# A change to a kernel

A Trainium2 kernel in raw Bass. Each change is traced through the code before it is run; then its result is given, and at the end why.

## The inputs

From the reference program:

~~~python
D_MODEL = 2048
BATCH = 1
SEQ = 256
DEPTH = 1
N_META = 16
GRID_W = 64
C_HY = 1024
HY_ORDER = 2
HY_EMB = 33
HY_HID = 64
SHORT_K = 3
C_FN = 1024
FN_GROUPS = 4
C_NA = 1024
NA_HEADS = 16
NA_HEAD_DIM = C_NA // NA_HEADS
NA_KH_MAX = 8
NA_KW = 16
NA_QB = 16
NA_KU = 32
N_BRANCH = 3
EPS = 1e-6
NEG_INF = -1e30
SPLIT_SIZES = ((HY_ORDER + 1) * C_HY, C_HY, C_FN, C_FN, 3 * C_NA, C_NA, N_BRANCH * D_MODEL)
N_IN = sum(SPLIT_SIZES)
kernel_name = 'hybrid_hyena_fnet_natten_encoder'
_drawn_inputs = setup_inputs
def setup_inputs(seed: int = 0) -> dict:
    key = jax.random.key(seed)
    ks = jax.random.split(key, 24)
    def nrm(k, shape, std):
        return std * jax.random.normal(k, shape, jnp.float32)
    L = SEQ + N_META
    decay0 = jnp.linspace(math.log(1e-2) / 1.5, math.log(1e-2) / 0.3, C_HY, dtype=jnp.float32)
    return {
        'x': nrm(ks[0], (BATCH, SEQ, D_MODEL), 1.0),
        'meta_tokens': nrm(ks[1], (N_META, D_MODEL), 1.0),
        'norm_g': 1.0 + nrm(ks[2], (DEPTH, D_MODEL), 0.02),
        'w_in': nrm(ks[3], (DEPTH, D_MODEL, N_IN), D_MODEL ** -0.5),
        'hy_conv_w': nrm(ks[4], (DEPTH, SHORT_K, (HY_ORDER + 1) * C_HY), SHORT_K ** -0.5),
        'hy_conv_b': nrm(ks[5], (DEPTH, (HY_ORDER + 1) * C_HY), 0.02),
        'hy_flt_w1': nrm(ks[6], (DEPTH, HY_EMB, HY_HID), HY_EMB ** -0.5),
        'hy_flt_b1': nrm(ks[7], (DEPTH, HY_HID), 0.1),
        'hy_flt_w2': nrm(ks[8], (DEPTH, HY_HID, HY_HID), HY_HID ** -0.5),
        'hy_flt_b2': nrm(ks[9], (DEPTH, HY_HID), 0.1),
        'hy_flt_w3': nrm(ks[10], (DEPTH, HY_HID, HY_HID), HY_HID ** -0.5),
        'hy_flt_b3': nrm(ks[11], (DEPTH, HY_HID), 0.1),
        'hy_flt_w4': nrm(ks[12], (DEPTH, HY_HID, HY_ORDER * 2 * C_HY), 0.5 * L ** -0.5),
        'hy_flt_freq': 1.0 + nrm(ks[13], (DEPTH, HY_HID), 0.1),
        'hy_decay': jnp.broadcast_to(decay0, (DEPTH, HY_ORDER, 2, C_HY)) + nrm(ks[14], (DEPTH, HY_ORDER, 2, C_HY), 0.1),
        'hy_skip': nrm(ks[15], (DEPTH, HY_ORDER, C_HY), 0.5),
        'na_rpb': nrm(ks[16], (DEPTH, NA_HEADS, 2 * NA_KH_MAX - 1, 2 * NA_KW - 1), 0.1),
        'na_meta_bias': nrm(ks[17], (DEPTH, NA_HEADS, N_META), 0.1),
        'w_branch_a': nrm(ks[18], (DEPTH, C_HY, D_MODEL), C_HY ** -0.5),
        'w_branch_b': nrm(ks[19], (DEPTH, C_FN, D_MODEL), C_FN ** -0.5),
        'w_branch_c': nrm(ks[20], (DEPTH, C_NA, D_MODEL), C_NA ** -0.5),
        'w_out': nrm(ks[21], (DEPTH, D_MODEL, D_MODEL), D_MODEL ** -0.5),
        'final_g': 1.0 + nrm(ks[22], (D_MODEL,), 0.02),
    }
def setup_inputs(seed=0):
    import zlib
    import numpy as np
    out = dict(_drawn_inputs(seed))
    spreads = {}
    factors = {'norm_g': 4.802,
     'hy_conv_b': 3.776,
     'na_rpb': 50.936,
     'na_meta_bias': 173.157,
     'final_g': 22.656}
    for name, (base, spread) in spreads.items():
        noise = np.random.default_rng([zlib.crc32(name.encode()), seed]).standard_normal(out[name].shape)
        drawn = base * np.exp(spread * noise) if base else spread * noise
        out[name] = jnp.asarray(drawn.astype(out[name].dtype))
    for name, factor in factors.items():
        out[name] = (out[name] * factor).astype(out[name].dtype)
    return out
~~~

## The kernel

This version passes the check below. Parts that the changes do not touch are left out, as marked.

~~~python
from contextlib import ExitStack
import math
import numpy as np
import concourse.bass as bass
from concourse import mybir
F32 = mybir.dt.float32
F32R = mybir.dt.float32r
ALU = mybir.AluOpType
ACT = mybir.ActivationFunctionType
D = 2048
L = 272
NM = 16
NG = L - NM
C = 1024
CC = 256
CH = C // CC
KT = D // 128
# ... lines 18 to 21 left out
HC = HEADS // CH
RPB_R, RPB_C = 15, 31
HID, EMB = 64, 33
FFT_N = 2 * L
HL = L // 2
TOK = [(NM, 128), (NM + 128, 128), (0, NM)]
BLOCKS = [("u", 0, L), ("q", 6 * C, NG), ("k", 7 * C, L), ("v", 8 * C, L), ("x1", C, L), ("x2", 2 * C, NG + 2),
# ... lines 29 to 31 left out
EARLY = 4
W2 = CH * S1
WB = 2 * CC
# ... lines 35 to 38 left out
FK = CC // 2 + 1
STACK = 64 + NM
# ... lines 41 to 43 left out
TWO_PI = 2.0 * math.pi
MAGIC = 1.5 * 2.0 ** 23
BT = NM + 6 * GRID_W + NM
RPB_W = 5 * RPB_C + GRID_W
CLAMP = 3.1415925
# ... lines 49 to 57 left out
    before = 2 + c * NBLK + BLOCK_AT[name] + 1
# ... lines 59 to 78 left out
    return np.concatenate([hi, under], axis=1), lo
# ... lines 80 to 84 left out
    half = (pos[:HL, None] + 0.5) * om[None, :]
# ... lines 86 to 96 left out
    filt = two_parts(np.concatenate([cosk[te, first], sink[te, first], cosk[to, first], sink[to, first],
                                     cosk[te, extra], sink[te, extra], cosk[to, extra], sink[to, extra]], axis=1),
                     np.concatenate([cosk[tr, first] * is_even, sink[tr, first] * is_even,
                                     cosk[tr, first] * (1.0 - is_even), sink[tr, first] * (1.0 - is_even),
                                     cosk[tr, extra], sink[tr, extra]], axis=1))
    hi, lo = filt
    more = [part[:, 512 + 2 * NM * tt:512 + 2 * NM * tt + 2 * NM] for tt in range(2) for part in (hi, lo)]
    filt = np.concatenate([hi[:, 0:512]] + more + [hi[:, 512 + 4 * NM:]], axis=1), lo[:, 0:512]
# ... lines 105 to 129 left out
    seen = (col[None, :] >= cs[:, None]) & (col[None, :] < cs[:, None] + KW)
    mask = np.where(seen, 0.0, -1e30).astype(f32)
    mask = mask[::-1]
    return tables, np.ascontiguousarray(z[FPOS].T), negt, np.concatenate([mask, mask]), np.eye(128, dtype=f32)
def build(nc, x, meta, w_stream, filt_in, sym_in, fch_in, ftok_in, net_in, negt_in, mask_in, ident_in, params_in, w4,
          decay, rpb, mbias, final_g, out):
    y_dram = nc.dram_tensor("branch_y", [3, 128, 2 * CH, NG], F32, kind="Internal").ap()
    at = [(nc.sbuf_base + 63) // 64 * 64]
    def place(name, shape, dt=F32):
        t = nc.alloc_sbuf_tensor_at(name, shape, dt, offset=at[0])
        at[0] += (4 * int(np.prod(shape[1:])) + 63) // 64 * 64
        assert at[0] <= nc.sbuf_usable_end, (name, at[0])
        return t
    params = place("params", [128, 128])
    ident = place("ident", [128, 128])
    negt = place("negt", [128, 3])
    mask = place("mask", [128, GRID_W])
    stat = place("stat", [128, 16])
    raw_at = at[0]
    raw = place("raw", [128, 4, 8 * CC])
    at[0] = raw_at
    w_lo = place("w_lo", [128, 4, 2, 4 * CC], F32R)
    xn_at = at[0]
    xn_hi = place("xn_hi", [128, KT, L], F32R)
    xn_lo = place("xn_lo", [128, KT, L], F32R)
    w_hi = place("w_hi", [128, 2, 2, 4 * CC], F32R)
# ... lines 156 to 160 left out
    hid_s = place("hid_s", [128, L], F32R)
# ... lines 162 to 167 left out
    at[0] = w4_at
# ... lines 169 to 186 left out
    at[0] = attn_at
# ... lines 188 to 190 left out
    at[0] = attn_end
# ... lines 192 to 195 left out
    at[0] = x2_at
    sd = place("sd", [128, 2, CC])
    at[0] = x2_end
# ... lines 199 to 203 left out
    at[0] = fold_at
    v = place("v", [128, 2, L])
    at[0] = fold_end
# ... lines 207 to 215 left out
    at[0] = qk_at
# ... lines 217 to 223 left out
    at[0] = qk_end
    u = place("u", [128, 2, L])
    prod = place("prod", [128, 3, 2, CC])
# ... lines 227 to 236 stand in the diff
    m_lo = place("m_lo", [128, KT, NG], F32R)
    m_end = at[0]
    at[0] = mix_at
    y_raw = place("y_raw", [128, 3, 2 * CH * NG])
    at[0] = m_end
# ... lines 242 to 247 left out
    at[0] = xn_at
    xg_lo = place("xg_lo", [128, KT, NG], F32R)
    at[0] = xn_at
    h = place("h", [128, 2, D])
    fg = place("fg", [128, D])
    at[0] = m_end
# ... lines 254 to 257 left out
    with ExitStack() as ctx:
        ps = ctx.enter_context(nc.psum_tensor("ps", [128, 8, 512], F32))
        def sem(name):
            return ctx.enter_context(nc.semaphore(name))
        w_landed = [sem(f"w_landed{i}") for i in range(4)]
        hi_done = sem("hi_done")
        lo_done = sem("lo_done")
        half_used = sem("half_used")
        out_mm = sem("out_mm")
        mt_mm = sem("mt_mm")
# ... lines 268 to 273 stand in the diff
        mask_landed = sem("mask_landed")
        w4_landed = sem("w4_landed")
        dec_landed = sem("dec_landed")
        hid_hi = sem("hid_hi")
        hid_done = sem("hid_done")
        w4hi_done = sem("w4hi_done")
        w4lo_done = sem("w4lo_done")
        mlp_mm = sem("mlp_mm")
        mlp_red = sem("mlp_red")
        mlp_sin = sem("mlp_sin")
# ... lines 284 to 291 left out
        xt_lo = sem("xt_lo")
# ... lines 293 to 362 left out
        zeroed = sem("zeroed")
        dve_link = sem("dve_link")
        block = ctx.enter_context(nc.Block())
# ... lines 366 to 377 stand in the diff
                sp.wait_ge(half_used, 2 * (w - 3))
                sp.dma_start(raw[:, w % 4, :], w_stream[w]).then_inc(w_landed[w % 4], 16)
            sp.wait_ge(f_done, 1)
            sp.dma_start(out[0:128, :], hg[:, 0, :]).then_inc(out_written, 16)
            sp.wait_ge(f_done, 2)
            sp.dma_start(out[128:256, 0:D // 2], hg[:, 1, 0:D // 2]).then_inc(out_written, 16)
            sp.wait_ge(out_written, 48)
        @block.gpsimd
        def _(pool):
# ... lines 387 to 392 stand in the diff
                    pool.wait_ge(env_done, 3 * g)
                for rows in (slice(0, HID), slice(HID, 2 * HID)):
                    pool.dma_start(w4s[rows, :, :].rearrange("p d n -> p (d n)"), w4[g]).then_inc(w4_landed, 16)
                pool.dma_start(absd[:, :, :].rearrange("p d n -> p (d n)"),
                               decay[g].partition_broadcast(128)).then_inc(dec_landed, 16)
            for stacked in (sd_rest[0:STACK, :, :].rearrange("p d n -> p (d n)"), uT_hi[0:STACK, 2, :],
                            vT_rest[0:STACK, :], pT_rest[0:STACK, :]):
                nc.gpsimd.memset(stacked.bitcast(F32), 0.0).then_inc(zeroed, 1)
            def load_table(name, table, hi, lo, n):
                pool.dma_start(hi, table[:, 0:n]).then_inc(table_landed[name], 16)
                pool.dma_start(lo, table[:, n:]).then_inc(table_landed[name], 16)
            pool.wait_ge(x_landed[1], 16)
# ... lines 405 to 419 left out
            def make_bias(c):
# ... lines 421 to 427 left out
                for lo in (0, NM + 6 * GRID_W):
                    last = nc.gpsimd.tensor_copy(bias_t[:, :, lo:lo + NM], meta_t[:, :].rearrange("p (h m) -> p h m", h=HC))
# ... lines 430 to 461 left out
            pool.wait_ge(half_used, 2 * W3)
# ... lines 463 to 473 left out
        def _(pe):
            mm = nc.tensor.matmul
            def three(out_ap, a_hi, a_lo, b_hi, b_lo, first, last, skip=False):
                mm(out_ap, a_hi, b_hi, start=first, stop=False)
                mm(out_ap, a_hi, b_lo, start=False, stop=False)
                return mm(out_ap, a_lo, b_hi, start=False, stop=last)
            def stacked(out_ap, a, b, first, last):
# ... lines 481 to 491 stand in the diff
                    if k >= 4:
# ... lines 493 to 501 stand in the diff
                bank = 6 + (tt == 1)
                if tt == 0:
                    pe.wait_ge(w4lo_done, g + 1)
# ... lines 505 to 516 left out
            def filter_xy(g):
                pe.wait_ge(sdlo_done, 3 * g + 2)
                pe.wait_ge(h4_read, 3 * g + 3)
                for ri in range(2):
                    into = [ps[:, 7 - tt, CC * ri:CC * ri + CC] for tt in range(2)]
                    for tt in range(2):
                        col = 256 * tt + 128 * ri
                        three(into[tt], filt_hi[:, col:col + 128], filt_lo[:, col:col + 128], sd_hi[:, tt, ri, :],
                              sd_lo[:, tt, ri, :], True, False)
                    if ri == 0:
                        pe.wait_ge(sdlo_done, 3 * g + 3)
                    for tt in range(2):
                        col = FSTACK + 256 * tt + 128 * ri
                        last = stacked(into[tt], filt_hi[0:STACK, col:col + 128], sd_rest[0:STACK, ri, :], False, True)
                        if ri == 1:
                            last.then_inc((kx_mm, ky_mm)[tt], 1)
            def filter_f(g):
                bank = 7
                pe.wait_ge(kx_evac, g + 1)
                for ri in range(2):
                    out_ap, wide_ap = (ps[0:n, bank, CC * ri:CC * ri + CC] for n in (NM, 3 * NM))
                    col, step = 512 + NM * ri, 4 * NM
                    mm(wide_ap, filt_hi[:, col:col + 3 * NM], sd_hi[:, 0, ri, :], start=True, stop=False)
                    mm(out_ap, filt_hi[:, col:col + NM], sd_lo[:, 0, ri, :], start=False, stop=False)
                    stacked(out_ap, filt_hi[0:STACK, FSTACK + col:FSTACK + col + NM], sd_rest[0:STACK, ri, :], False, False)
                    col += step
# ... lines 543 to 571 stand in the diff
                        dst = ps[:, bank, CC * t + 128 * i:CC * t + 128 * i + 128] if t < 2 else \
                            ps[0:n, bank + 1, 128 * i:128 * i + 128]
                        last = nc.tensor.transpose(dst, src[:, i, p:p + n], ident[:, :])
                last.then_inc(t_mm, 1)
            def forward(f, bank):
                fp, fn = TOK[f]
                for ri in range(2):
                    out_ap = ps[0:fn, bank, CC * ri:CC * ri + CC]
# ... lines 580 to 582 left out
                    last = stacked(out_ap, sym_hi[0:STACK, rest:rest + fn], uT_hi[0:STACK, 2, :], False, True)
                last.then_inc(fwd_mm, 1)
            def inverse():
                for i in range(2):
                    for ri in range(2):
# ... lines 588 to 593 left out
                        last = stacked(out_ap, y_hi[0:STACK, 2, ri, 128 * i:128 * i + 128], sym_hi[0:STACK, back:back + HL],
                                       False, True)
                last.then_inc(inv_mm, 1)
            def scores(hh):
                for a in range(2):
# ... lines 599 to 601 left out
                    last = mm(ps[:, 6 + a, 0:L], q_both, k_lo[:, hh, ks], start=False, stop=True)
# ... lines 603 to 620 left out
            def fnet_channels(t, bank):
                p, n = TOK[t]
                cols = (slice(0, FK + 1), slice(FK - 1, 2 * FK), slice(0, 2 * FK))[t]
                for i in range(2):
                    last = three(ps[0:n, bank, cols], fi_hi[:, i, p:p + n], fi_lo[:, i, p:p + n], fch_hi[:, i, cols],
                                 fch_lo[:, i, cols], i == 0, i == 1)
                last.then_inc(n1_mm, 1)
            def fnet_tokens():
                for i in range(2):
                    out_ap = ps[:, 4, NG * i:NG * i + NG]
                    for ri in range(2):
# ... lines 632 to 635 left out
                        last = stacked(out_ap, p2_hi[0:STACK, 2, k0:k0 + 128], ftok_hi[0:STACK, 3 + tab, :], False, ri == 1)
                last.then_inc(n2_mm, 1)
            def wide_slab(w, pair, a_hi, a_lo, k0, count, p0):
                for kh in range(2):
                    pe.wait_ge(lo_done, 2 * w + kh + 1)
                    for tt in range(2):
                        toks = slice(p0 + 128 * tt, p0 + 128 * tt + 128)
                        for kk in range(2):
                            k = k0 + 2 * kh + kk
                            cols = slice(WB * kk, WB * kk + WB)
                            last = three(ps[:, pair + tt, :], a_hi[:, k, toks], a_lo[:, k, toks], w_hi[:, w % 2, kh, cols],
                                         w_lo[:, w % 4, kh, cols], k == 0, k == count - 1)
                        if tt == 0 and w >= W3 and k == count - 1:
# ... lines 649 to 677 stand in the diff
                    if t % 2 == 0:
                        pe.wait_ge(proj_read, 1 + c * NBLK + t // 2 - (c == LAST and name == "fgate"))
# ... lines 680 to 685 stand in the diff
                        if c == 0:
                            pe.wait_ge(zeroed, 5)
                            pe.wait_ge(n1_lo, 1)
                            fnet_channels(2, 4)
                        filter_f(2 * c)
                    if t == 1:
                        if c == 0:
                            pe.wait_ge(table_landed["ftok"], 32)
# ... lines 694 to 844 left out
        def _(act):
            A = nc.scalar.activation
            def split(w, part):
                act.wait_ge(w_landed[w % 4], (w // 4 + 1) * 16)
                if w > 1:
                    act.wait_ge(half_used, 2 * (w - 2) + part + 1)
                A(w_hi[:, w % 2, part, :], raw[:, w % 4, 1024 * part:1024 * part + 1024], ACT.Copy).then_inc(hi_done, 1)
            def split_both(w):
                for part in range(2):
                    split(w, part)
            def square(t):
                n = TOK[t][1]
                act.wait_ge(x_landed[t], 16)
                if t < 2:
                    act.wait_ge(x_sq, t + 1)
                A(ps[0:n, 4:8, :].rearrange("p a n -> p (a n)"), xin[0:n, t, :], ACT.Square,
                  accum_out=stat[0:n, t:t + 1]).then_inc(x_sq, 1)
            def deviation(t, squares_):
                n = TOK[t][1]
                act.wait_ge(x_sq, squares_)
                A(stat[0:n, 8 + t:9 + t], stat[0:n, t:t + 1], ACT.Sqrt, scale=1.0 / D, bias=stat[0:n, 11:12]).then_inc(x_std, 1)
            def sine(layer):
                act.wait_ge(mlp_red, layer + 1)
                A(hid[:, :], red[:, 0, :], ACT.Sin).then_inc(mlp_sin, 1)
            def turned_high(ks):
                for k in ks:
# ... lines 871 to 891 stand in the diff
                act.wait_ge(dec_landed, 16 * g + 16)
                A(absd[:, :, :], absd[:, :, :], ACT.Abs).then_inc(dec_abs, 1)
# ... lines 894 to 899 stand in the diff
                    act.wait_ge(h4_read, m - 1)
                A(envel[0:n, m % 2, :, :], absd[0:n, :, :], ACT.Exp, scale=negt[0:n, tt:tt + 1]).then_inc(env_done, 1)
            def sd_high(g, tt):
                n = TOK[tt][1]
                act.wait_ge(sd_done, 3 * g + tt + 1)
                if tt < 2:
                    ins = A(sd_hi[:, tt, :, :], sd[:, :, :], ACT.Copy)
                else:
                    A(sd_rest[0:n, :, :], sd[0:n, :, :], ACT.Copy)
                    ins = A(sd_rest[32:32 + n, :, :], sd[0:n, :, :], ACT.Copy)
                ins.then_inc(sdhi_done, 1)
            def keep_x(g):
# ... lines 912 to 915 left out
                A(kspec[:, o_, 0, :, :].rearrange("p r n -> p (r n)"), ps[:, 7, :], ACT.Copy).then_inc(kx_evac, 1)
            def keep_f(g):
                act.wait_ge(kf_mm, g + 1)
                if g > 1:
# ... lines 920 to 937 stand in the diff
                    if at_ == (1, 0):
                        keep_f(2 * c)
                    if at_ == (1, 1):
                        envelope(a, 0)
                        envelope(a, 1)
                    if at_ == (2, 0):
                        sd_high(a, 0)
                        envelope(a, 2)
                    if at_ == (3, 0):
                        sd_high(a, 1)
                    if at_ == (3, 1):
                        sd_high(a, 2)
                    if at_ == (4, 2):
                        keep_x(a)
                if c + 1 < CH:
                    b = 2 * c + 2
                    if at_ == (15, 1):
                        weights4(b)
                    if at_ == (16, 1):
                        envelope(b, 0)
                        envelope(b, 1)
                    if at_ == (17, 0):
                        sd_high(b, 0)
                        envelope(b, 2)
                    if at_ == (18, 0):
                        sd_high(b, 1)
                    if at_ == (18, 1):
                        sd_high(b, 2)
            def evac(c, name, b):
                bank = bank_of(c, b)
# ... lines 968 to 970 left out
                if name in ("u", "x1", "x2"):
                    dst = {"u": u, "x1": x1, "x2": x2}[name]
                    t0 = {"u": 0, "x1": 8, "x2": 16}[name]
                    p0 = L - BLOCKS[b][2]
# ... lines 975 to 1023 left out
            def spectra(c, fs, order):
                for f in fs:
                    n = TOK[f][1]
                    act.wait_ge(y_full, c * 6 + (3 * order + f + 1))
                    ins = A(y_hi[0:n, f, :, :], prod[0:n, 2, :, :], ACT.Copy)
                    if f == 2:
                        ins = A(y_hi[32:32 + n, f, :, :], prod[0:n, 2, :, :], ACT.Copy)
                    ins.then_inc(yhi_done, 1)
            def soft(c, hh):
                act.wait_ge(smax_done, c * HC + hh + 1)
                for a in range(2):
                    ins = A(sco[:, a, :], sco[:, a, :], ACT.Exp, bias=stat[:, 2 + a:3 + a], accum_out=stat[:, 4 + a:5 + a])
                ins.then_inc(exp_done, 1)
            def split_branch(b):
                act.wait_ge(y_landed[b], 16)
                A(yb_hi[:, b, :, :].rearrange("p k n -> p (k n)"), y_raw[:, PLACE[b], :], ACT.Copy).then_inc(bhi_done, 1)
            def gated(j, b):
                m = 3 * j + b
                act.wait_ge(half_used, 2 * (W2 + S2 * j + 6 * b + 4))
# ... lines 1043 to 1048 left out
            def channels_high(f, second):
                if not second:
                    for r in range(2):
                        half = slice(FK * r, FK * r + FK)
                        act.wait_ge(n1_mm, f * 3 + r + 1)
                        A(p2_hi[:, r, half], ps[:, 4 + r, half], ACT.Copy).then_inc(n1_hi, 1)
                else:
                    act.wait_ge(n1_mm, f * 3 + 3)
# ... lines 1057 to 1074 stand in the diff
                    split(slab_of(c, t) + 2, 0)
                    filter_step(c, t, 1)
                    split(slab_of(c, t) + 2, 1)
                    filter_step(c, t, 2)
                    if t in (3, 11):
                        turned(c * 3 + (1 if t == 3 else 3), t_hi, uT_hi[:, 0:2, :], uT_hi[:, 2, :], 4, t_mm)
                    if t % 2 and BLOCKS[t // 2][0] != "v" and (c < LAST or t not in (15, 19)):
                        evac(c, BLOCKS[t // 2][0], t // 2)
# ... lines 1083 to 1143 left out
            A(hg[:, 1, D // 2:], hg[:, 1, D // 2:], ACT.Copy, scale=stat[:, 7:8]).then_inc(f1_done, 1)
            act.wait_ge(f1_done, 1)
            act.dma_start(out[128:256, D // 2:], hg[:, 1, D // 2:]).then_inc(out_written, 16)
        @block.vector
        def _(dve):
            V = nc.vector
            def lo_part(dst, src, hi):
                return V.tensor_tensor(dst, src, hi.bitcast(F32), ALU.subtract)
            def split(w, part):
                dve.wait_ge(hi_done, 2 * w + part + 1)
                lo_part(w_lo[:, w % 4, part, :], raw[:, w % 4, 1024 * part:1024 * part + 1024],
                        w_hi[:, w % 2, part, :]).then_inc(lo_done, 1)
            def split_both(w):
                for part in range(2):
                    split(w, part)
            class turn:
                n = 0
            def link(ins):
# ... lines 1162 to 1180 stand in the diff
                V.reciprocal(stat[0:n, 12 + t:13 + t], stat[0:n, 8 + t:9 + t]).then_inc(x_rstd, 1)
                dve.wait_ge(x_rstd, nth)
            def turned_low(ks):
                for k in ks:
                    dve.wait_ge(xt_hi, k + 1)
                    V.scalar_tensor_tensor(xn_lo[:, k, :], ps[:, 4 + k % 4, 0:L], params[:, NGC + k:NGC + k + 1],
                                           xn_hi[:, k, :].bitcast(F32), ALU.mult, ALU.subtract).then_inc(xt_lo, 1)
            def weights4_low(g):
# ... lines 1189 to 1198 stand in the diff
            deviation(1, 3)
# ... lines 1200 to 1217 stand in the diff
                dve.wait_ge(env_done, m + 1)
                if tt == 0:
                    link(V.memset(env[0:1, 1, :], 0.0))
                dve.wait_ge(h4_mm, m + 1)
                V.tensor_tensor(hm[0:n, :, :].rearrange("p d n -> p (d n)"), ps[0:n, 6 + (tt == 1), :],
                                env.rearrange("p d n -> p (d n)"), ALU.mult).then_inc(h4_read, 1)
                dve.wait_ge(h4_read, m + 1)
                if m:
                    dve.wait_ge(sdlo_done, m)
                V.tensor_tensor(sd[0:n, 0, :], hm[0:n, 0, :], hm[0:n, 1, :], ALU.add)
                V.tensor_tensor(sd[0:n, 1, :], hm[0:n, 0, :], hm[0:n, 1, :], ALU.subtract).then_inc(sd_done, 1)
            def sd_low(g, tt):
                n, m = TOK[tt][1], 3 * g + tt
                dve.wait_ge(sdhi_done, m + 1)
                if tt < 2:
                    lo_part(sd_lo[:, tt, :, :], sd[:, :, :], sd_hi[:, tt, :, :]).then_inc(sdlo_done, 1)
                else:
                    lo_part(sd_rest[64:64 + n, :, :], sd[0:n, :, :], sd_rest[0:n, :, :]).then_inc(sdlo_done, 1)
            def sum_f(g):
                dve.wait_ge(kf_half, g + 1)
                rows = kspec[0:NM, g % 2, 2, :, :].rearrange("p r n -> p (r n)")
                V.tensor_tensor(rows, rows, ps[0:NM, 7, :], ALU.add).then_inc(kf_evac, 1)
            def both_bins(g):
                o_ = g % 2
                dve.wait_ge(kx_evac, g + 1)
                dve.wait_ge(ky_mm, g + 1)
                even, mirrored = (kspec[:, o_, f, :, :].rearrange("p r n -> p (r n)") for f in range(2))
# ... lines 1245 to 1251 stand in the diff
                    a = 2 * c + 1
                    if at_ == (0, 1):
                        both_bins(2 * c)
                    if at_ == (0, 2):
                        weights4_low(a)
                    if at_ == (1, 0):
                        sum_f(2 * c)
                    if at_ == (2, 0):
                        sum_and_difference(a, 0)
# ... lines 1261 to 1286 left out
            def fold_fin(c, b):
                dve.wait_ge(half_used, halves_of(c, b))
                src = ps[:, bank_of(c, b):bank_of(c, b) + 2, 0:L]
                mirror = src[:, :, ::-1]
                V.tensor_copy(fi[:, :, NM + 128:L], mirror[:, :, 0:128])
                link(V.tensor_copy(fi[:, :, 7:14], mirror[:, :, 128:135]))
                V.tensor_copy(fi[:, :, 14:16], src[:, :, 0:137:136])
                V.tensor_tensor(fi[:, :, NM:NM + 128], src[:, :, 1:129], fi[:, :, NM + 128:L], ALU.add)
                link(V.tensor_tensor(fi[:, :, 0:7], src[:, :, 129:136], fi[:, :, 7:14], ALU.add))
                V.tensor_tensor(fi[:, :, NM + 128:L], src[:, :, 1:129], fi[:, :, NM + 128:L], ALU.subtract)
                V.tensor_tensor(fi[:, :, 7:14], src[:, :, 129:136], fi[:, :, 7:14], ALU.subtract).then_inc(fi_done, 1)
            def fin_low(c):
                dve.wait_ge(fihi_done, c + 2)
                lo_part(fi_lo[:, :, :], fi[:, :, :], fi_hi[:, :, :]).then_inc(proj_read, 1)
# ... lines 1301 to 1379 left out
            def biased(c, hh):
# ... lines 1381 to 1384 left out
                for a in range(2):
                    b0 = NM + 2 * GRID_W if a == 0 else 0
                    ins = V.tensor_tensor_reduce(sco[:, a, :], ps[:, 6 + a, 0:L], bias_t[:, hh, b0:b0 + L], 1.0, -3.0e38,
# ... lines 1388 to 1390 left out
            def normalized(c, hh):
                dve.wait_ge(exp_done, c * HC + hh + 1)
                link(V.reciprocal(stat[:, 8:10], stat[:, 4:6]))
                for a in range(2):
                    ins = V.tensor_scalar(sco[:, a, :], sco[:, a, :], stat[:, 8 + a:9 + a], None, ALU.mult)
# ... lines 1396 to 1400 left out
            def attended(c, hh):
                r = slice(64 * (hh % 2), 64 * (hh % 2) + 64)
                dve.wait_ge(o_half, c * HC + hh + 1)
                rows = o[r, hh // 2, :].rearrange("p (r n) -> p r n", r=4)
                V.tensor_tensor(rows, rows, ps[r, 7, NG:2 * NG].rearrange("p (r n) -> p r n", r=4)[:, :, ::-1],
                                ALU.add).then_inc(o_done, 1)
            def channels_low(f, second):
                if not second:
                    for r in range(2):
                        dve.wait_ge(n1_hi, f * 3 + r + 1)
                        half = slice(FK * r, FK * r + FK)
                        lo_part(p2_lo[:, r, half], ps[:, 4 + r, half], p2_hi[:, r, half]).then_inc(n1_lo, 1)
                else:
                    dve.wait_ge(n1_hi, f * 3 + 3)
                    lo_part(p2_hi[64:64 + NM, 2, :], ps[0:NM, 4, 0:2 * FK], p2_hi[0:NM, 2, :]).then_inc(n1_lo, 1)
            def fourier_gated(f, gate_read):
# ... lines 1417 to 1420 left out
                V.scalar_tensor_tensor(ystage[:, :, :], ps[:, 4, :].rearrange("p (i n) -> p i n", i=2), 0.5,
                                       gate[:, :, :], ALU.mult, ALU.mult).then_inc(yb_done, 1)
            def split_branch(b):
# ... lines 1424 to 1442 stand in the diff
                    if t in (7, 9, 11, 13):
                        biased(c, (t - 7) // 2)
                    split(slab_of(c, t) + 2, 0)
                    filter_step(c, t, 1)
                    if t == 7:
                        normalized(c, 0)
                        evac(c, "v", 3)
                    split(slab_of(c, t) + 2, 1)
# ... lines 1451 to 1619 left out
def kernel(x, meta_tokens, norm_g, w_in, hy_conv_w, hy_conv_b, hy_flt_w1, hy_flt_b1, hy_flt_w2, hy_flt_b2, hy_flt_w3,
# ... lines 1621 to 1623 left out
    from concourse.bass_utils import run_bass_kernel_spmd
    def host(a):
        return np.asarray(a)
    tables, zT, negt, mask, ident = constants()
# ... lines 1628 to 1634 stand in the diff
                                  np.stack([host(hy_flt_b1)[0], host(hy_flt_b2)[0], host(hy_flt_b3)[0],
                                            host(hy_flt_freq)[0]], axis=1),
                                  np.pad(zT, ((0, HID - EMB), (0, 0)))], axis=1),
        "negt_in": negt,
        "mask_in": mask,
        "ident_in": ident,
        "params_in": np.concatenate([by_tile(hy_conv_w, 24), by_tile(hy_conv_b, 24), by_tile(hy_skip, 8),
                                     by_tile(norm_g, 16)], axis=1),
        "w4": host(hy_flt_w4)[0].reshape(HID, 2, 2, CH, CC).transpose(3, 1, 0, 2, 4).reshape(NG_F, HID, 2 * CC),
# ... lines 1644 to 1655 left out
~~~

## The check

Each version is built for the chip and then run in the instruction-level simulator with its race detector on. The run must end, and the outputs must be finite and agree with the reference within bounds. A version can fail by a data race, a semaphore race, a deadlock, NaN or inf, wrong values, a read of memory that it has not written, or a refusal by the build. The simulator fills memory that was never written with NaN and refuses most reads of bytes that still belong to an earlier tile. The race detector takes semaphore waits and drains, with what follows from them, as order. Queue order serves between TensorE's matmuls and transposes, except in the row-tile case below; on another engine it does not order a compute instruction's write after an earlier compute instruction's read, whatever the distance. It also counts as data races, when nothing orders them, two engines on one PSUM bank and 32-partition quadrant, reads included; two matmuls from different row tiles of one tiling mode into one bank and quadrant; and two Pool instructions in which different Q7 cores both read or both write the same 16 partitions, the cores being counted from each operand's start partition. A wait on an engine's compute instruction covers its earlier compute instructions. Most reads of SBUF or PSUM bytes last written under another tensor's name are refused, padding included.

## Change 1, to the kernel above

~~~diff
--- before.py
+++ after.py
@@ -227,10 +227,10 @@
     at[0] = xin_at
     xin = place("xin", [128, 3, D])
     at[0] = attn_at
-    net = place("net", [HID, 3 * HID + 4 + L])
+    net = place("net", [128, 3 * HID + 4 + L])
     mlpw, zt = net[:, 0:3 * HID + 4], net[0:EMB, 3 * HID + 4:]
-    red = place("red", [HID, 4, L])
-    hid = place("hid", [HID, L])
+    red = place("red", [128, 4, HL])
+    hid = place("hid", [128, HL])
     assert at[0] <= attn_end
     at[0] = mix_at
     m_hi = place("m_hi", [128, KT, NG], F32R)
@@ -268,6 +268,7 @@
         x_landed = [sem(f"x_landed{i}") for i in range(3)]
         first_landed = sem("first_landed")
         meta_scaled = sem("meta_scaled")
+        meta_zeroed = sem("meta_zeroed")
         ident_landed = sem("ident_landed")
         small_landed = sem("small_landed")
         table_landed = {n: sem(f"{n}_landed") for n in ("filt", "sym", "fch", "ftok")}
@@ -366,12 +367,12 @@
         SMALL = 10
         @block.sync
         def _(sp):
-            sp.dma_start(net[:, :], net_in).then_inc(first_landed, 16)
-            sp.dma_start(xin[0:NM, 2, :], meta).then_inc(x_landed[2], 16)
+            sp.dma_start(net[0:HID, :], net_in).then_inc(first_landed, 16)
+            sp.dma_start(net[HID:128, 0:3 * HID + 4], net_in[:, 0:3 * HID + 4]).then_inc(first_landed, 16)
+            sp.dma_start(xin[0:32, 2, :], meta).then_inc(x_landed[2], 16)
             sp.dma_start(xin[:, 0, :], x[0:128, :]).then_inc(x_landed[0], 16)
             sp.dma_start(xin[:, 1, :], x[128:256, :]).then_inc(x_landed[1], 16)
             sp.dma_start(ident[:, :], ident_in).then_inc(ident_landed, 16)
-            sp.wait_ge(x_landed[1], 16)
             for w in range(4):
                 sp.dma_start(raw[:, w, :], w_stream[w]).then_inc(w_landed[w], 16)
             for w in range(4, NW):
@@ -387,6 +388,9 @@
             pool.dma_start(params[:, :], params_in).then_inc(small_landed, 16)
             pool.dma_start(negt[:, :], negt_in).then_inc(small_landed, 16)
             pool.dma_start(mask[:, :], mask_in).then_inc(mask_landed, 16)
+            for n, rows in enumerate((slice(32, 64), slice(64, 128))):
+                nc.gpsimd.memset(xin[rows, 2, :], 0.0).then_inc(meta_zeroed, 1)
+                pool.wait_ge(meta_zeroed, n + 1)
             def load_filter(g):
                 if g:
                     pool.wait_ge(h4_mm, 3 * g)
@@ -481,11 +485,15 @@
                 return mm(out_ap, a, b, start=first, stop=last)
             def mlp_matmul(layer):
                 if layer == 0:
-                    pe.wait_ge(first_landed, 16)
-                    ins = mm(ps[0:HID, 3, 0:L], mlpw[0:EMB, 0:HID], zt[:, :], start=True, stop=True)
+                    pe.wait_ge(first_landed, 32)
                 else:
                     pe.wait_ge(mlp_sin, layer)
-                    ins = mm(ps[0:HID, 3, 0:L], mlpw[:, HID * layer:HID * layer + HID], hid[:, :], start=True, stop=True)
+                for part in range(2):
+                    rows = slice(HID * part, HID * part + HID)
+                    if layer == 0:
+                        ins = mm(ps[rows, 3, 0:HL], mlpw[0:EMB, 0:HID], zt[:, HL * part:HL * part + HL], start=True, stop=True)
+                    else:
+                        ins = mm(ps[rows, 3, 0:HL], mlpw[rows, HID * layer:HID * layer + HID], hid[rows, :], start=True, stop=True)
                 ins.then_inc(mlp_mm, 1)
             def turn_x(ks):
                 for k in ks:
@@ -493,9 +501,8 @@
                         pe.wait_ge(xt_lo, k - 3)
                     if k == 8:
                         pe.wait_ge(x1_scaled, 2)
-                    for t, (p, n) in enumerate(TOK):
-                        last = nc.tensor.transpose(ps[:, 4 + k % 4, p:p + n], xin[0:n, t, 128 * k:128 * k + 128],
-                                                   ident[0:n, 0:n])
+                    for t, p in ((2, 0), (0, NM), (1, NM + 128)):
+                        last = nc.tensor.transpose(ps[:, 4 + k % 4, p:p + 128], xin[:, t, 128 * k:128 * k + 128], ident[:, :])
                     last.then_inc(xt_mm, 1)
             def make_h4(g, tt):
                 p, n = TOK[tt]
@@ -543,29 +550,33 @@
                     mm(out_ap, filt_hi[:, col:col + NM], sd_lo[:, 1, ri, :], start=False, stop=False)
                     last = mm(wide_ap, filt_hi[:, col:col + 3 * NM], sd_hi[:, 1, ri, :], start=False, stop=True)
                 last.then_inc(kf_mm, 1)
+            def proj_half(w, bank, half, p0, nt):
+                pe.wait_ge(lo_done, 2 * w + nt + 1)
+                for k in range(8):
+                    cols = slice(128 * k, 128 * k + 128)
+                    last = three(ps[:, bank + nt, 0:L - p0], w_hi[:, w % 2, nt, cols], w_lo[:, w % 4, nt, cols],
+                                 xn_hi[:, 8 * half + k, p0:L], xn_lo[:, 8 * half + k, p0:L], half == 0 and k == 0,
+                                 half == 1 and k == 7)
+                last.then_inc(half_used, 1)
             def proj_slab(w, bank, half, p0):
                 for nt in range(2):
-                    pe.wait_ge(lo_done, 2 * w + nt + 1)
-                    for k in range(8):
-                        cols = slice(128 * k, 128 * k + 128)
-                        last = three(ps[:, bank + nt, 0:L - p0], w_hi[:, w % 2, nt, cols], w_lo[:, w % 4, nt, cols],
-                                     xn_hi[:, 8 * half + k, p0:L], xn_lo[:, 8 * half + k, p0:L], half == 0 and k == 0,
-                                     half == 1 and k == 7)
-                    last.then_inc(half_used, 1)
-            def first_slab():
-                for nt in range(2):
-                    pe.wait_ge(lo_done, nt + 1)
-                    for k in range(8):
-                        if nt == 0:
-                            pe.wait_ge(xt_lo, k + 1)
-                        elif k == 4:
-                            turn_x(range(12, KT))
-                        cols = slice(128 * k, 128 * k + 128)
-                        last = three(ps[:, nt, 0:L], w_hi[:, 0, nt, cols], w_lo[:, 0, nt, cols], xn_hi[:, k, :], xn_lo[:, k, :],
-                                     k == 0, False)
-                    last.then_inc(half_used, 1)
-                    if nt == 0:
-                        turn_x(range(8, 12))
+                    proj_half(w, bank, half, p0, nt)
+            def first_slabs():
+                for k in range(KT):
+                    w, kk = k // 8, k % 8
+                    cols = slice(128 * kk, 128 * kk + 128)
+                    pe.wait_ge(xt_lo, k + 1)
+                    for nt in range(2):
+                        if kk == 0:
+                            pe.wait_ge(lo_done, 2 * w + nt + 1)
+                        last = three(ps[:, nt, 0:L], w_hi[:, w, nt, cols], w_lo[:, w, nt, cols], xn_hi[:, k, :], xn_lo[:, k, :],
+                                     k == 0, k == KT - 1)
+                        if kk == 7:
+                            last.then_inc(half_used, 1)
+                    if k + 4 < KT:
+                        turn_x(range(k + 4, k + 5))
+                    if k in (1, 8):
+                        mlp_matmul(1 + k // 8)
             def turn(src, bank):
                 for t, (p, n) in enumerate(TOK):
                     for i in range(2):
@@ -649,29 +660,25 @@
                             last.then_inc(out_mm, 1)
                     last.then_inc(half_used, 1)
             mlp_matmul(0)
-            mlp_matmul(1)
             pe.wait_ge(ident_landed, 16)
+            pe.wait_ge(meta_zeroed, 2)
             pe.wait_ge(meta_scaled, 1)
             pe.wait_ge(x_scaled, 1)
             pe.wait_ge(x1_scaled, 1)
             turn_x(range(4))
-            mlp_matmul(2)
-            turn_x(range(4, 8))
-            first_slab()
-            pe.wait_ge(xt_lo, KT)
+            first_slabs()
+            proj_half(2, 2, 0, NM, 0)
             pe.wait_ge(hid_done, 1)
             make_h4(0, 0)
             make_h4(0, 1)
-            proj_slab(1, 0, 1, 0)
+            proj_half(2, 2, 0, NM, 1)
+            proj_half(3, 2, 1, NM, 0)
             make_h4(0, 2)
-            proj_slab(2, 2, 0, NM)
-            proj_slab(3, 2, 1, NM)
+            proj_half(3, 2, 1, NM, 1)
             pe.wait_ge(proj_read, 1)
             pe.wait_ge(table_landed["fch"], 32)
             fnet_channels(0, 4)
             fnet_channels(1, 5)
-            pe.wait_ge(table_landed["filt"], 32)
-            filter_xy(0)
             for c in range(CH):
                 for t in range(S1):
                     name, _, n = BLOCKS[t // 2]
@@ -680,6 +687,11 @@
                     if c == LAST and name in ("fin", "fgate"):
                         q = t - 14 if name == "fin" else t - 16
                         wide_slab(slab_of(c, t), PAIR["gate", 0, 0], xn_hi, xn_lo, 4 * q, KT, NM)
+                    elif c == 0 and t == 0:
+                        proj_half(EARLY, 0, 0, 0, 0)
+                        pe.wait_ge(table_landed["filt"], 32)
+                        filter_xy(0)
+                        proj_half(EARLY, 0, 0, 0, 1)
                     else:
                         proj_slab(slab_of(c, t), 2 * (t // 2 % 2), t % 2, L - n)
                     if t == 0:
@@ -871,21 +883,30 @@
                     act.wait_ge(xt_mm, k + 1)
                     A(xn_hi[:, k, :], ps[:, 4 + k % 4, 0:L], ACT.Copy, scale=params[:, NGC + k:NGC + k + 1]).then_inc(xt_hi, 1)
             act.wait_ge(eps_set, 1)
-            A(stat[:, 15:16], stat[:, 11:12], ACT.Sin)
+            A(stat[:, 15:16], stat[:, 11:12], ACT.Sqrt)
             square(2)
-            sine(0)
             deviation(2, 1)
             square(0)
             deviation(0, 2)
             square(1)
             deviation(1, 3)
+            act.wait_ge(small_landed, 32)
+            split(0, 0)
+            turned_high(range(1))
+            split(0, 1)
+            turned_high(range(1, 2))
+            sine(0)
+            turned_high(range(2, 5))
+            split(1, 0)
+            turned_high(range(5, 7))
+            split(1, 1)
+            turned_high(range(7, 9))
             sine(1)
-            act.wait_ge(small_landed, 32)
-            turned_high(range(2))
-            split(0, 0)
-            turned_high(range(2, 5))
-            split(0, 1)
-            turned_high(range(5, 8))
+            turned_high(range(9, 12))
+            split(2, 0)
+            turned_high(range(12, 14))
+            split(2, 1)
+            turned_high(range(14, KT))
             def weights4(g):
                 act.wait_ge(w4_landed, 32 * g + 32)
                 A(w4_hi[:, :, :], w4s[:, :, :], ACT.Copy).then_inc(w4hi_done, 1)
@@ -894,6 +915,11 @@
                 act.wait_ge(dec_abs, g + 1)
             weights4(0)
             sine(2)
+            act.wait_ge(mlp_sin, 3)
+            for part in range(2):
+                ins = A(hid_s[0:HID, HL * part:HL * part + HL], hid[HID * part:HID * part + HID, :], ACT.Copy)
+            ins.then_inc(hid_hi, 1)
+            act.wait_ge(zeroed, 1)
             def envelope(g, tt):
                 n, m = TOK[tt][1], 3 * g + tt
                 if m > 1:
@@ -920,18 +946,11 @@
                     act.wait_ge(y_full, 6 * (g // 2) - 3 + 3 * (g % 2))
                 A(kspec[0:NM, g % 2, 2, :, :].rearrange("p r n -> p (r n)"), ps[2 * NM:3 * NM, 7, :],
                   ACT.Copy).then_inc(kf_half, 1)
-            turned_high(range(8, 12))
-            split(1, 0)
-            act.wait_ge(mlp_sin, 3)
-            A(hid_s[0:HID, :], hid[:, :], ACT.Copy).then_inc(hid_hi, 1)
-            turned_high(range(12, KT))
-            split(1, 1)
-            act.wait_ge(zeroed, 1)
             def filter_step(c, t, place_):
                 at_ = (t, place_)
                 if c >= 0:
                     a = 2 * c + 1
-                    if at_ == (0, 0):
+                    if at_ == (0, 0 if c else 1):
                         keep_x(2 * c)
                     if at_ == (0, 1):
                         weights4(a)
@@ -1057,18 +1076,21 @@
                     for row in (0, 32):
                         ins = A(p2_hi[row:row + NM, 2, :], ps[0:NM, 4, 0:2 * FK], ACT.Copy)
                     ins.then_inc(n1_hi, 1)
-            for p in range(EARLY):
-                filter_step(-1, 16 + p, 0)
-                split(p + 2, 0)
-                filter_step(-1, 16 + p, 1)
-                split(p + 2, 1)
-                filter_step(-1, 16 + p, 2)
-                if p == 1:
-                    evac(-1, "fin", 7)
-                if p == 3:
-                    act.wait_ge(zeroed, 5)
-                    channels_high(0, False)
-                    evac(-1, "fgate", 9)
+            act.wait_ge(xt_lo, KT)
+            envelope(0, 0)
+            envelope(0, 1)
+            split_both(3)
+            evac(-1, "fin", 7)
+            sd_high(0, 0)
+            split(4, 0)
+            sd_high(0, 1)
+            envelope(0, 2)
+            split(4, 1)
+            sd_high(0, 2)
+            split_both(5)
+            act.wait_ge(zeroed, 5)
+            channels_high(0, False)
+            evac(-1, "fgate", 9)
             for c in range(0, CH):
                 for t in range(S1):
                     filter_step(c, t, 0)
@@ -1162,19 +1184,27 @@
                 turn.n += 1
                 ins.then_inc(dve_link, 1)
                 dve.wait_ge(dve_link, turn.n)
-            def mlp_layer(layer):
-                dve.wait_ge(mlp_mm, layer + 1)
-                link(V.tensor_scalar(red[:, 0, :], ps[0:HID, 3, 0:L], mlpw[:, 3 * HID + layer:3 * HID + layer + 1],
-                                     mlpw[:, 3 * HID + 3:3 * HID + 4], ALU.add, ALU.mult))
-                link(V.tensor_scalar(red[:, 1, :], red[:, 0, :], 1.0 / TWO_PI, MAGIC, ALU.mult, ALU.add))
-                link(V.tensor_scalar(red[:, 2, :], red[:, 1, :], -MAGIC, None, ALU.add))
+            def mlp_steps(layer, ns):
                 c1 = float(np.float32(6.28125))
                 c2 = float(np.float32(TWO_PI - c1))
                 c3 = float(np.float32(TWO_PI - c1 - c2))
-                link(V.scalar_tensor_tensor(red[:, 1, :], red[:, 2, :], -c1, red[:, 0, :], ALU.mult, ALU.add))
-                link(V.scalar_tensor_tensor(red[:, 3, :], red[:, 2, :], -c2, red[:, 1, :], ALU.mult, ALU.add))
-                link(V.scalar_tensor_tensor(red[:, 1, :], red[:, 2, :], -c3, red[:, 3, :], ALU.mult, ALU.add))
-                V.tensor_scalar(red[:, 0, :], red[:, 1, :], CLAMP, -CLAMP, ALU.min, ALU.max).then_inc(mlp_red, 1)
+                for n in ns:
+                    if n == 0:
+                        dve.wait_ge(mlp_mm, layer + 1)
+                        link(V.tensor_scalar(red[:, 0, :], ps[:, 3, 0:HL], mlpw[:, 3 * HID + layer:3 * HID + layer + 1],
+                                             mlpw[:, 3 * HID + 3:3 * HID + 4], ALU.add, ALU.mult))
+                    elif n == 1:
+                        link(V.tensor_scalar(red[:, 1, :], red[:, 0, :], 1.0 / TWO_PI, MAGIC, ALU.mult, ALU.add))
+                    elif n == 2:
+                        link(V.tensor_scalar(red[:, 2, :], red[:, 1, :], -MAGIC, None, ALU.add))
+                    elif n == 3:
+                        link(V.scalar_tensor_tensor(red[:, 1, :], red[:, 2, :], -c1, red[:, 0, :], ALU.mult, ALU.add))
+                    elif n == 4:
+                        link(V.scalar_tensor_tensor(red[:, 3, :], red[:, 2, :], -c2, red[:, 1, :], ALU.mult, ALU.add))
+                    elif n == 5:
+                        link(V.scalar_tensor_tensor(red[:, 1, :], red[:, 2, :], -c3, red[:, 3, :], ALU.mult, ALU.add))
+                    else:
+                        V.tensor_scalar(red[:, 0, :], red[:, 1, :], CLAMP, -CLAMP, ALU.min, ALU.max).then_inc(mlp_red, 1)
             def deviation(t, nth):
                 n = TOK[t][1]
                 dve.wait_ge(x_std, nth)
@@ -1189,10 +1219,9 @@
                 dve.wait_ge(w4hi_done, g + 1)
                 lo_part(w4_lo[:, :, :], w4s[:, :, :], w4_hi[:, :, :]).then_inc(w4lo_done, 1)
             V.memset(stat[:, 11:12], EPS).then_inc(eps_set, 1)
-            dve.wait_ge(first_landed, 16)
-            mlp_layer(0)
+            dve.wait_ge(first_landed, 32)
+            mlp_steps(0, range(7))
             deviation(2, 1)
-            mlp_layer(1)
             V.tensor_scalar(xin[0:NM, 2, :], xin[0:NM, 2, :], stat[0:NM, 14:15], None, ALU.mult).then_inc(meta_scaled, 1)
             deviation(0, 2)
             V.tensor_scalar(xin[:, 0, :], xin[:, 0, :], stat[:, 12:13], None, ALU.mult).then_inc(x_scaled, 1)
@@ -1200,18 +1229,28 @@
             for cols in (slice(0, D // 2), slice(D // 2, D)):
                 V.tensor_scalar(xin[:, 1, cols], xin[:, 1, cols], stat[:, 13:14], None, ALU.mult).then_inc(x1_scaled, 1)
             dve.wait_ge(small_landed, 32)
-            turned_low(range(2))
             split(0, 0)
-            turned_low(range(2, 5))
+            turned_low(range(1))
             split(0, 1)
-            turned_low(range(5, 8))
-            mlp_layer(2)
+            turned_low(range(1, 3))
+            for k in range(3, 7):
+                turned_low(range(k, k + 1))
+                mlp_steps(1, range(2 * (k - 3), min(2 * (k - 3) + 2, 7)))
+                if k in (4, 6):
+                    split(1, (k - 4) // 2)
+            turned_low(range(7, 10))
+            for k in range(10, 14):
+                turned_low(range(k, k + 1))
+                mlp_steps(2, range(2 * (k - 10), min(2 * (k - 10) + 2, 7)))
+                if k in (11, 13):
+                    split(2, (k - 11) // 2)
+            turned_low(range(14, KT))
             weights4_low(0)
-            turned_low(range(8, 12))
-            split(1, 0)
             dve.wait_ge(hid_hi, 1)
-            lo_part(hid_s[HID:2 * HID, :], hid[:, :], hid_s[0:HID, :]).then_inc(hid_done, 1)
-            turned_low(range(12, KT))
+            for part in range(2):
+                cols = slice(HL * part, HL * part + HL)
+                ins = lo_part(hid_s[HID:2 * HID, cols], hid[HID * part:HID * part + HID, :], hid_s[0:HID, cols])
+            ins.then_inc(hid_done, 1)
             def sum_and_difference(g, tt):
                 n, m = TOK[tt][1], 3 * g + tt
                 env = envel[0:n, m % 2, :, :]
@@ -1245,7 +1284,6 @@
                 odd = ps[:, 6, :]
                 link(V.tensor_tensor(mirrored, even, odd, ALU.subtract))
                 V.tensor_tensor(even, even, odd, ALU.add).then_inc(k_done, 1)
-            split(1, 1)
             def filter_step(c, t, place_):
                 at_ = (t, place_)
                 if c >= 0:
@@ -1424,19 +1462,21 @@
                 dve.wait_ge(bhi_done, b + 1)
                 lo_part(yb_lo[:, b, :, :].rearrange("p k n -> p (k n)"), y_raw[:, PLACE[b], :],
                         yb_hi[:, b, :, :].rearrange("p k n -> p (k n)")).then_inc(blo_done, 1)
-            for p in range(EARLY):
-                filter_step(-1, 16 + p, 0)
-                split(p + 2, 0)
-                filter_step(-1, 16 + p, 1)
-                split(p + 2, 1)
-                filter_step(-1, 16 + p, 2)
-                if p == 1:
-                    fold_fin(-1, 7)
-                    fin_low(-1)
-                if p == 3:
-                    dve.wait_ge(zeroed, 5)
-                    channels_low(0, False)
-                    evac(-1, "fgate", 9)
+            split_both(3)
+            fold_fin(-1, 7)
+            sum_and_difference(0, 0)
+            fin_low(-1)
+            sd_low(0, 0)
+            sum_and_difference(0, 1)
+            split(4, 0)
+            sd_low(0, 1)
+            sum_and_difference(0, 2)
+            split(4, 1)
+            sd_low(0, 2)
+            split_both(5)
+            dve.wait_ge(zeroed, 5)
+            channels_low(0, False)
+            evac(-1, "fgate", 9)
             for c in range(0, CH):
                 for t in range(S1):
                     filter_step(c, t, 0)
@@ -1628,7 +1668,7 @@
     by_tile = lambda a, n: host(a).reshape(-1, n, 128).transpose(2, 0, 1).reshape(128, -1)
     arrays = {
         "x": host(x)[0],
-        "meta": host(meta_tokens),
+        "meta": np.pad(host(meta_tokens).reshape(NM, D), ((0, 32 - NM), (0, 0))),
         "w_stream": slab_stream(host(w_in)[0], host(w_branch_a)[0], host(w_branch_b)[0], host(w_branch_c)[0], host(w_out)[0]),
         **{n + "_in": np.concatenate(t, axis=1) for n, t in tables.items()},
         "net_in": np.concatenate([np.pad(host(hy_flt_w1)[0], ((0, HID - EMB), (0, 0))), host(hy_flt_w2)[0], host(hy_flt_w3)[0],
~~~

### Trace

1. Hunks in order.
- Placement: `net` [128, 468], `red` [128, 4, 136] and `hid` [128, 136], so the MLP is folded into two 64-partition halves (HID = 64, HL = 136).
- New semaphore `meta_zeroed`.
- SP: two DMAs into `net` on `first_landed`; `meta` goes to `xin[0:32, 2, :]`; the wait before the `raw` loads is gone.
- Pool: two memsets of `xin` rows 32..63 and 64..127.
- PE: `mlp_matmul` runs per half in bank 3; `turn_x` uses full 128-row transposes in banks 4..7; `proj_half`, `first_slabs` and a new prologue order are added, and `filter_xy(0)` moves inside slab EARLY.
- ACT: a new prologue, `hid_s` filled by two copies, `keep_x` moved for c = 0, the early loop unrolled.
- DVE: `mlp_steps` sliced between `turned_low` calls, `hid_s` low part by two subtractions, the early loop unrolled.
- Host: `meta` padded to 32 rows.

2. Inputs of the MLP. `net[0:64]` takes all of `net_in`, and `net[64:128, 0:196]` takes its first 196 columns. Both DMAs increment one semaphore; PE and DVE both wait for 32, the full total, so no partial count can satisfy them. The unwritten part, `net[64:128, 196:]`, is never read, because `zt` is `net[0:EMB, ...]`. `red` and `hid` shrink in bytes per partition and `net` keeps its size, so space closes.

3. Bank 3. Do two row tiles collide? In layers 1 and 2, part 0 reads rows 0..63 and writes partitions 0..63; part 1 reads rows 64..127 and writes 64..127. The quadrants are disjoint, so neither collision nor zero-region clearing applies. In layer 1 PE waits `mlp_sin` 1, which follows `mlp_red` 1 and thus DVE's read of bank 3. The same chain covers the rewrites of `red` and `hid`.

4. `xin[:, 2, :]`. Who writes rows 16..127? The padded DMA writes 0..31, and the memsets write 32..63 and 64..127. PE waits `meta_zeroed` 2, and `meta_scaled` follows ACT's wait on `x_landed[2]`. Transpose t = 2 fills columns 0..127; then t = 0 rewrites 16..143 and t = 1 fills 144..271. These are PE writes in program order, and the final contents are right.

5. `first_slabs`, run by hand. k = 0 needs `xt_lo` 1 and `lo_done` 1 and 2; DVE gives split(0,0), turned_low(0), split(0,1). Then `turn_x(4)` runs. k = 1 issues `mlp_matmul(1)`, needing `mlp_sin` 1; ACT runs `sine(0)` after turned_high(1). DVE's first layer-1 step comes after turned_low(3), whose transposes are in the initial four. k = 7 raises `half_used` to 1 and 2; ACT's split(2,0) and split(2,1) need exactly those. k = 8 needs `lo_done` 3 and 4, given after turned_low(4) and turned_low(6), then `mlp_matmul(2)` needs `mlp_sin` 2, which ACT issues after turned_high(8), itself from `turn_x(8)` after k = 4. DVE's layer-2 steps start after turned_low(10). k = 15 closes banks 0 and 1 with `half_used` 3 and 4. No cycle appears.

6. `hid_s`. ACT writes `hid_s[0:HID, HL * part:...]` from `hid[HID * part:...]`: one input each, starting at partition 0 and then 64, output at 0. A single-input copy with another output start is fine.
DVE then runs `lo_part(hid_s[HID:2 * HID, cols], hid[HID * part:HID * part + HID, :], hid_s[0:HID, cols])`, and `lo_part` is `V.tensor_tensor(dst, src, hi.bitcast(F32), ALU.subtract)`. Are its two SBUF inputs on the same start partition?
Part 0: `hid[0:64]` and `hid_s[0:64]`, both 0.
Part 1: `hid[64:128]` starts at 64 and `hid_s[0:64, 136:272]` starts at 0. Both tensors are placed by `place`, so both are SBUF.
The Trainium skill's Vector engine page, on two Vector instructions with no wait between them, states that the compiler back end compares the start partitions of the SBUF inputs of `tensor_tensor` and refuses a differing pair with NCC_IBIR297. Here 64 differs from 0. The old line used `hid[:, :]` and `hid_s[0:HID, :]`, both starting at 0.

7. Do other printed two-input DVE lines share the shape? `sd_low` uses `sd[0:n]` with `sd_rest[0:n]`. `attended` has one PSUM input. `mlp_steps` reads `red[:, a, :]` from partition 0 throughout. `channels_low` has one PSUM input. Only part 1 of step 6 breaks the rule. Nothing before it on DVE rewrites the operand into another form, and the instruction is emitted unconditionally.

8. Early order. `fold_fin(-1, 7)` reads banks 0 and 1, finished at `half_used` 4. Then `sum_and_difference(0, 0)` frees bank 6 for `make_h4(0, 2)`; the wait inside `make_h4` is left out. ACT split(4,0) needs `half_used` 5, from `proj_half(2, 2, 0, NM, 0)`, before `hid_done` is needed; split(4,1) needs 6 and split(5, ...) needs 7 and 8, both reachable. Bank 3 is rewritten by slab 2 only after `hid_done`.

9. Slab EARLY at c = 0: `filter_xy(0)` sits between the halves, and ACT runs split(6,0), needing `half_used` 9, before `keep_x(0)` at place 1. That matches PE's order, since the first half raises 9 before `filter_xy`. It closes.

10. Weighing: the printed ordering holds, and the numerics of the folding are right. The one fault is the second `hid_s` subtraction, a `tensor_tensor` with SBUF inputs at partitions 64 and 0. It is met at build time, before any schedule matters. Forecast: the build refuses the kernel.

Verdict before the run: the build refuses it (chance of passing: 5 in 100).

### Result

The version passed the check. It also gave the right result on a Trainium2 chip.

## Why change 1 passed

A near version failed with a data race:

~~~text
RaceCondition: Serialization hazard (Pool instruction with Q7 core 0 writing SBUF partitions 32-47 then Pool instruction with Q7 core 2 writing SBUF partitions 32-47): the earlier instruction is Pool instruction #8 and engine Pool is only synchronized with Pool instructions through #4 when the current instruction issues; two Q7 cores both reading, or both writing, the same 16 SBUF partitions at the same time can corrupt data and hang the Pool engine (seen on trn2 hardware). Make the Pool engine wait for the earlier instruction's completion before it issues the current one.
Earlier instruction:
[cut]
~~~

From that version to this one:

~~~diff
--- before.py
+++ after.py
@@ -389,6 +389,7 @@
             pool.dma_start(negt[:, :], negt_in).then_inc(small_landed, 16)
             pool.dma_start(mask[:, :], mask_in).then_inc(mask_landed, 16)
-            for rows in (slice(32, 64), slice(64, 128)):
+            for n, rows in enumerate((slice(32, 64), slice(64, 128))):
                 nc.gpsimd.memset(xin[rows, 2, :], 0.0).then_inc(meta_zeroed, 1)
+                pool.wait_ge(meta_zeroed, n + 1)
             def load_filter(g):
                 if g:
~~~

The delicate place is Pool's zeroing of `xin`. The rule, from the message, is that two Pool instructions in which different Q7 cores write the same 16 partitions need a completion wait between them. Cores are counted from each operand's start.

`xin[32:64, 2, :]` starts at 32, so core 0 writes 32-47 and core 1 writes 48-63. `xin[64:128, 2, :]` puts cores 0 to 3 on 64-127. The two share no partitions.

The later `nc.gpsimd.memset(stacked.bitcast(F32), 0.0)` starts at partition 0. In it core 2 writes 32-47, core 3 writes 48-63 and core 4 writes 64-79 (`STACK` is 80).

The near version lacks only `pool.wait_ge(meta_zeroed, n + 1)`. Its message has core 0 and then core 2 writing 32-47. That fits the rows-32 memset followed by, likely, the first of the stacked memsets, the one on `sd_rest`. Here Pool waits for 1 and then 2, so both `xin` memsets are complete before any stacked memset issues. PE's `pe.wait_ge(meta_zeroed, 2)` orders only PE and could not protect Pool from itself.

The hazard is real on trn2. The near version on a chip: not run.

The trace in hindsight. The forecast was wrong. Step 6 took the Vector engine page's NCC_IBIR297 sentence as decisive for `hid[HID * part:HID * part + HID, :]` against `hid_s[0:HID, cols]`. Its partition numbers, 64 and 0, are right, but this version built and also ran correctly on the chip, so page and result disagree on that refusal.

The same page's hang model needed a test that step 6 skipped. The next Vector instruction, from `split_both(3)`, has its first input and its output in quadrant 0, against quadrant 2 for both in the subtraction. It is therefore held, and the model predicts no hang.

Step 4 checked the memsets for coverage and for PE's wait on `meta_zeroed`. No step asked which Q7 cores write which partitions, although the check states that rule and `slice(32, 64)`, `slice(64, 128)` and `0:STACK` are printed. Step 7's "breaks the rule" falls with step 6.

To carry over. When a change adds Pool memsets at a nonzero start partition, count the Q7 cores from each operand's start against the neighbouring Pool instructions, and look for a Pool wait wherever different cores write the same 16 partitions.
